# A change to a kernel

A Trainium2 kernel in raw Bass. Each change is traced through the code before it is run; then its result is given, and at the end why.

## The inputs

From the reference program:

~~~python
D_MODEL = 1024
BATCH = 1
SEQ = 512
DEPTH = 2
DEC_BATCH = 8
DEC_SEQ = 1
PAST_LEN = 1024
PAGE_SIZE = 128
N_A_LAYERS = DEPTH // 2
N_B_LAYERS = DEPTH - N_A_LAYERS
A_HEADS = 8
A_DK = D_MODEL // A_HEADS
A_DV = D_MODEL // A_HEADS
CONV_W = 4
CHUNK = 64
A_QKV = 2 * A_HEADS * A_DK + A_HEADS * A_DV
A_IN = A_QKV + A_HEADS * A_DV + 2 * A_HEADS
B_HEADS = 16
B_KV_HEADS = 4
B_HD = D_MODEL // B_HEADS
B_GROUP = B_HEADS // B_KV_HEADS
WINDOW = 128
BLOCK = 128
ROT_DIM = B_HD // 4
ROPE_THETA = 500000.0
D_FF = 2816
N_EXPERTS = 8
TOP_K = 2
D_FF_EXPERT = 1024
N_DENSE = (DEPTH + 1) // 2
N_MOE = DEPTH // 2
EPS = 1e-6
kernel_name = "yoco_gdn_swa_sink_moe_step"
~~~

The reference program's inputs, by name, type and shape:

~~~text
x_prompt: float32 [1, 512, 1024]
x_sample: float32 [8, 1, 1024]
state_conv: float32 [1, 8, 3, 3072]
state_delta: float32 [1, 8, 8, 128, 128]
cache_k_win: float32 [8, 128, 4, 64]
cache_v_win: float32 [8, 128, 4, 64]
a_norm: float32 [1, 1024]
a_w_in: float32 [1, 1024, 4112]
a_conv_w: float32 [1, 4, 3072]
a_A_log: float32 [1, 8]
a_dt_bias: float32 [1, 8]
a_o_norm: float32 [1, 128]
a_w_out: float32 [1, 1024, 1024]
kv_norm: float32 [1024]
w_kv: float32 [1024, 512]
k_norm: float32 [64]
b_norm: float32 [1, 1024]
b_w_q: float32 [1, 1024, 1024]
b_q_norm: float32 [1, 64]
b_sinks: float32 [1, 16]
b_w_o: float32 [1, 1024, 1024]
ffn_norm: float32 [2, 1024]
dense_w_gu: float32 [1, 1024, 5632]
dense_w_down: float32 [1, 2816, 1024]
moe_router: float32 [1, 1024, 8]
moe_router_b: float32 [1, 8]
moe_w_gu: float32 [1, 8, 1024, 2048]
moe_w_down: float32 [1, 8, 1024, 1024]
~~~

## The kernel

This version passes the check below. Parts that the changes do not touch are left out, as marked.

~~~python
from contextlib import ExitStack
import numpy as np
import concourse.bass as bass
from concourse import mybir
F32 = mybir.dt.float32
F32R = mybir.dt.float32r
I32 = mybir.dt.int32
ALU = mybir.AluOpType
ACT = mybir.ActivationFunctionType
AX = mybir.AxisListType.X
ds = bass.ds
D = 1024
KT = D // 128
TP, TS = 512, 8
NT = TP + TS
# ... lines 16 to 19 left out
NCH = TP // C
FF = 2816
NFF = FF // 128
NE, FE = 8, 1024
SLOTS = 160
BASE = 128
OVER = SLOTS - BASE
FAR = 65536
ROUNDS = -(-NT // SLOTS)
# ... lines 29 to 34 left out
WIDE = 16
CI, CONE, CU, CHALFEYE = (128 * i for i in range(4))
# ... lines 37 to 55 left out
VA, VKV, VB, VF, VO, VK, VQ = 0, 8, 16, 24, 40, 41, 42
# ... lines 57 to 64 left out
    at = i % 64
# ... lines 66 to 103 left out
    def __init__(self, eng, sem, base=0):
        self.eng, self.sem, self.base, self.k = eng, sem, base, 0
# ... lines 106 to 113 left out
def split_buffers(nc, ctx, name):
    return [ctx.enter_context(nc.sbuf_tensor(f"{name}_{part}", [128, KT, NT], F32R)) for part in ("hi", "lo")]
def placed(nc, name, shape, dt, at):
    return nc.alloc_sbuf_tensor_at(name, shape, dt, offset=at)
def shared_buffers(nc, ctx):
    c = Core()
    c.base = {}
    def sb(name, shape, dt=F32):
        c.base[name] = -(-nc.sbuf_base // 32) * 32
        return ctx.enter_context(nc.sbuf_tensor(name, shape, dt))
    c.sem = lambda name: nc.alloc_semaphore(name=name)
# ... lines 125 to 132 left out
    c.P = ctx.enter_context(nc.psum_tensor("P", [128, 8, 512], F32))
# ... lines 134 to 137 left out
def cols(c, at, n=128):
# ... lines 139 to 143 left out
def load_chunk(c, sp, number, s, src, wait=True):
# ... lines 145 to 160 left out
    for to, of in parts:
        sp.dma_start(to, of).then_inc(c.raw_loaded[s], 16)
# ... lines 163 to 171 left out
class Stream:
# ... lines 173 to 176 left out
    def piece(self, g, raw, *split):
# ... lines 178 to 180 left out
        to = lambda ap: ap.rearrange("p (k i g d) -> p k i g d", k=KT, i=2, g=2)[:, :, :, g]
# ... lines 182 to 184 left out
    def start(self, c, sp, wait=True):
# ... lines 186 to 200 left out
    def split_lo(self, nc, c, dve, i, j):
        dve.wait_ge(c.hi_done, self.number(i, j) + 1)
        for g in range(self.pieces):
            raw, hi, lo = self.piece(g, c.w_raw[:, j % 2], c.w_hi[:, j % 2], c.w_lo[:, j % 2])
            ins = nc.vector.tensor_tensor(lo, raw, hi.bitcast(F32), ALU.subtract)
        ins.then_inc(c.lo_done, 1)
# ... lines 207 to 216 left out
class Handover:
    def __init__(self, c, name, gain, x, rstd, late):
        self.gain, self.late = gain, late
# ... lines 220 to 225 left out
    def high(self, nc, c, act, k):
        nc.scalar.activation(self.x_hi[:, k], c.h[:, k], ACT.Copy, scale=self.factor(c, k)).then_inc(self.hi_ready, 1)
    def low(self, nc, c, dve, k):
        dve.wait_ge(self.hi_ready, k + 1)
        nc.vector.scalar_tensor_tensor(self.x_lo[:, k], c.h[:, k], self.factor(c, k), self.x_hi[:, k].bitcast(F32),
                                       ALU.mult, ALU.subtract).then_inc(self.lo_ready, 1)
# ... lines 232 to 262 left out
def load_phase(nc, c, io, L, st):
    xt, rows, crow, srow, junk = L.x_tokens, L.vector_rows, L.conv_rows, L.state_rows, L.square_junk
# ... lines 265 to 268 left out
    ab_cleared, L.ab_loaded = c.sem("gate_cleared"), c.sem("gate_loaded")
    ident = cols(c, CI)
    r = L.token_sums
    of_tokens = lambda t: c.P[:, 2 * t:2 * t + 2].rearrange("p b (k x) -> p (b k) x", k=KT // 2)
    with nc.Block() as block:
# ... lines 274 to 279 left out
        def _(sp):
# ... lines 281 to 287 left out
            for at, col in ((0, NQKV * 128 + D), (32, NQKV * 128 + D + AH)):
                sp.dma_start(L.ab_raw[:, :, at:at + AH], w_in[:, :, col:col + AH]).then_inc(L.ab_loaded, 16)
        @block.tensor
        def _(pe):
# ... lines 292 to 303 left out
            pe.transpose(c.P[:, 1, 0:NVEC], rows[0:NVEC, :], ident[0:NVEC, 0:NVEC]).then_inc(other, 1)
            pe.wait_ge(taken, 2)
            pe.transpose(c.P[:, 2, 0:96], crow[0:96, :], ident[0:96, 0:96]).then_inc(other, 1)
# ... lines 307 to 368 left out
def project_in_phase(nc, c, inward, st, L, ys, slot_tokens):
    sem = lambda s: c.sem(f"in_{s}")
# ... lines 371 to 378 left out
    with nc.Block() as block:
        @block.gpsimd
        def _(pool):
# ... lines 382 to 386 left out
            many = ROUNDS * NE * SLOTS * WIDE // 128
            pool.dma_start(slot_tokens.rearrange("(p a) w -> p (a w)", p=128), L.zeros[:, 0:many].bitcast(I32)).then_inc(cleared, 16)
# ... lines 389 to 412 left out
        def _(act):
# ... lines 414 to 433 left out
            nc.scalar.activation(L.ab_hi[:], L.ab_raw[:], ACT.Copy).then_inc(ab_hi_ready, 1)
# ... lines 435 to 453 left out
        def _(dve):
            dve.sem_inc(evacuated, 4)
# ... lines 456 to 481 left out
            nc.vector.tensor_tensor(L.ab_lo[:], L.ab_raw[:], L.ab_hi[:].bitcast(F32), ALU.subtract).then_inc(ab_lo_ready, 1)
# ... lines 483 to 518 left out
        ins = three_products(nc, out, w_hi[:, k], w_lo[:, k], c.x_hi[:, k], c.x_lo[:, k], k == 0, k == KT - 1)
# ... lines 520 to 522 left out
class Lane:
# ... lines 524 to 526 left out
        self.at = {who: 0 for who in steps}
# ... lines 528 to 532 left out
    def after(self, eng, i, **steps):
        if 0 <= i < NCH:
            for who, step in steps.items():
                eng.wait_ge(self.sems[who], i * len(self.steps[who]) + self.steps[who].index(step) + 1)
def delta_phase(nc, c, io, L, sp_next, early, split):
# ... lines 538 to 551 left out
    sem = lambda s: c.sem(f"delta_{s}")
# ... lines 553 to 558 left out
    L.s_stored, L.stored = s_stored, stored
    gates_pe, gates_dve = sem("gates_pe"), sem("gates_dve")
    ident, ones = cols(c, CI), cols(c, CONE)
    both = (0, 1)
    bank = lambda g, b: c.P[:, 4 * g + b].rearrange("p (h x) -> p h x", h=HL)
# ... lines 564 to 579 left out
    S = L.s_state
# ... lines 581 to 591 left out
    col = lambda i: L.s_col[:, 2 * i:2 * i + 2]
# ... lines 593 to 595 left out
    with nc.Block() as block:
# ... lines 597 to 616 left out
        def _(pool):
# ... lines 618 to 665 left out
                    chain[g].done(nc.gpsimd.tensor_tensor(big("S", g, n + 1), big("S", g, n), per_head(small("e_last", g, n)), ALU.mult),
                                  "pool", n, "S_dec")
# ... lines 668 to 674 left out
            def mask_deltas(k):
                pool.wait_ge(s_scored, 1)
                pool.wait_ge(s_scaled, 4)
                nc.gpsimd.tensor_tensor(d_mask[:, k], prod[:, k].unsqueeze(1).broadcast_to([128, TS, 128]),
                                        cols(c, CPLACE, TS).unsqueeze(2).broadcast_to([128, TS, 128]), ALU.mult).then_inc(s_masked, 1)
# ... lines 680 to 727 left out
        def _(pe):
# ... lines 729 to 736 left out
            def blocks(to, lhs, rhs):
# ... lines 738 to 774 left out
            def first(g, n):
# ... lines 776 to 987 left out
        def _(act):
# ... lines 989 to 1069 left out
            def sample_squares():
# ... lines 1071 to 1075 left out
                nc.scalar.activation(col(SO), col(SO), ACT.Sqrt, scale=1.0 / DK, bias=cols(c, CEPS, 1)).then_inc(s_rooted, 1)
# ... lines 1077 to 1130 left out
        def _(dve):
# ... lines 1132 to 1165 left out
            def first(g, n):
# ... lines 1167 to 1225 left out
            def sample_dots():
# ... lines 1227 to 1230 left out
                nc.vector.tensor_reduce(col(DOT), dots, AX, ALU.add).then_inc(s_given, 1)
            def sample_pads():
                dve.wait_ge(s_cleared, 3)
                for i, part in enumerate((1, 0)):
                    to = pads[i].rearrange("p (h b) j -> p h (b j)", b=TS)[:, :, ::TS + 1]
                    nc.vector.tensor_copy(to, tok(part)).then_inc(s_padded, 1)
            def sample_factors():
# ... lines 1238 to 1242 left out
                tt(col(C2), col(C2), col(DOT), ALU.mult).then_inc(s_scaled, 1)
            def sample_deltas():
# ... lines 1245 to 1248 left out
                tt(delta, delta, per_row(col(BETA)), ALU.mult).then_inc(s_scaled, 2)
                dve.wait_ge(s_scaled, 3)
                tt(prod, delta, per_row(col(SK)), ALU.mult).then_inc(s_scaled, 1)
# ... lines 1252 to 1255 left out
            def sample_norm():
                dve.wait_ge(s_rooted, 2)
                own_chain.link(nc.vector.reciprocal(col(SO), col(SO)))
                tt(out, out, per_row(col(SO)), ALU.mult).then_inc(s_scaled, 1)
# ... lines 1260 to 1392 left out
class Split:
    def __init__(self, c, src):
        self.src, self.hi_ready, self.low_ready = src, c.sem("split_hi_ready"), c.sem("split_low_ready")
    def high(self, nc, c, act, tiles):
        for k in tiles:
            nc.scalar.activation(c.x_hi[:, k], self.src[:, k], ACT.Copy).then_inc(self.hi_ready, 1)
    def wait_tile(self, c, pe, k):
        pe.wait_ge(self.low_ready, k + 1)
    def low(self, nc, c, dve, tiles):
        for k in tiles:
            dve.wait_ge(self.hi_ready, k + 1)
            nc.vector.tensor_tensor(c.x_lo[:, k], self.src[:, k], c.x_hi[:, k].bitcast(F32), ALU.subtract).then_inc(self.low_ready, 1)
def add_to_residual_phase(nc, c, name, st, sp_first, sp_next, split, onward, nxt):
    ready, evacuated = (c.sem(f"{name}_{s}") for s in ("ready", "evacuated"))
    with nc.Block() as block:
# ... lines 1408 to 1442 left out
        def _(dve):
            dve.sem_inc(evacuated, 4)
# ... lines 1445 to 1462 left out
def gate_up_tensor(nc, c, pe, number, at, ready, gate_read, up_read, j, norm=None):
# ... lines 1464 to 1476 left out
def dense_phase(nc, c, io, inward, st_gu, st_down, sp_next, L, onward, nxt, sems):
# ... lines 1478 to 1480 left out
    with nc.Block() as block:
# ... lines 1482 to 1498 left out
        def _(pe):
            def gu(i, first):
                for j in range(2):
                    if first and j == 1:
                        inward.sum_up(c, pe, 2)
                        pe.wait_ge(inward.mean_ready, 1)
                    gate_up_tensor(nc, c, pe, st_gu.number(i, j), i * 2 + j, ready, gate_read, up_read, j,
                                   inward if first and j == 0 else None)
# ... lines 1507 to 1521 left out
        def _(act):
# ... lines 1523 to 1525 left out
            def gu(i, first=False, last=False):
                for j in range(2):
# ... lines 1528 to 1531 left out
                    if first and j == 0:
# ... lines 1533 to 1536 left out
                    nc.scalar.activation(L.f_hi[:, i * 2 + j], L.sf[:, j], ACT.Copy).then_inc(f_hi_ready, 1)
            gu(0, first=True)
# ... lines 1539 to 1555 left out
        def _(dve):
            dve.sem_inc(gate_read, 2)
            dve.sem_inc(up_read, 2)
            dve.sem_inc(added, 2)
            for k in inward.late:
                inward.low(nc, c, dve, k)
            def gu(i, first=False, last=False):
                for j in range(2):
                    if last and j == 1:
                        st_down.split_lo(nc, c, dve, 0, 0)
                    else:
                        st_gu.split_lo(nc, c, dve, i, j + 1)
                    if first and j == 0:
# ... lines 1569 to 1577 left out
                    nc.vector.tensor_tensor(L.f_lo[:, i * 2 + j], L.sf[:, j], L.f_hi[:, i * 2 + j].bitcast(F32),
                                            ALU.subtract).then_inc(f_ready, 1)
            gu(0, first=True)
# ... lines 1581 to 1583 left out
            for q in range(chunks):
                if q + 1 < chunks:
                    st_down.split_lo(nc, c, dve, 0, q + 1)
                else:
                    nxt.split_lo(nc, c, dve, 0, 0)
# ... lines 1589 to 1595 left out
class ExpertChunks:
# ... lines 1597 to 1607 left out
        self.at = {what: m for m, what in enumerate(order)}
    def source(self, io, m):
# ... lines 1610 to 1612 left out
        half = slice(0, FE) if kind == "gate" else slice(FE, 2 * FE)
# ... lines 1614 to 1618 left out
    def split_hi(self, nc, act, r, m):
# ... lines 1620 to 1622 left out
        nc.scalar.activation(self.hi[m % 6], self.raw[s], ACT.Copy).then_inc(self.hi_done, 1)
    def split_lo(self, nc, dve, r, m):
        dve.wait_ge(self.hi_done, r * self.n + (m + 1))
        dve.wait_ge(self.used, r * self.n + (m + 3))
        nc.vector.tensor_tensor(self.lo[m % 6], self.raw[m % len(self.raw)], self.hi[m % 6].bitcast(F32),
                                ALU.subtract).then_inc(self.lo_done, 1)
# ... lines 1629 to 1632 left out
AHEAD = 5
def out_and_expert_phase(nc, c, io, L, st, xs, ys, slot_tokens):
    sem = lambda s: c.sem(f"moe_{s}")
    b_ready, added = sem("b_ready"), sem("added")
    (h_turned, h_copied, h_squared, gained, logits_ready, ms_ready, root_ready, rstd_ready, hs_ready, hs_stored, own, chosen_ready,
     counted, slots_ready, g_diff, g_exp, picked, indexed, index_ready, rel_ready) = (sem(s) for s in
        ("h_turned", "h_copied", "h_squared", "gained", "logits_ready", "ms_ready", "root_ready", "rstd_ready", "hs_ready",
         "hs_stored", "own", "chosen_ready", "counted", "slots_ready", "g_diff", "g_exp", "picked", "indexed", "index_ready",
         "rel_ready"))
    (round_open, passed, x_turned, x_scaled, xo_done, x_hi_done, x_lo_done, sg_done, f_done, f_turned, f_hi_done, f_lo_done,
     fo_done, y_act, y_dve, y_last, near_in, out_ready, stored) = (sem(s) for s in
# ... lines 1644 to 1649 stand in the diff
    NB = NCH + 1
    blocks = [(n, 128 if n < NCH else TS) for n in range(NB)]
    thirds = lambda ap: [ap[:, i * D:(i + 1) * D] for i in range(2)]
# ... lines 1653 to 1659 left out
    xg = [[x_hi[:, (2 * part + e) * KT * BASE:(2 * part + e + 1) * KT * BASE].rearrange("p (k s) -> p k s", k=KT) for e in range(2)]
          for part in range(2)]
    xg_hi, xg_lo = xg
    x_lo = c.x_lo[:].rearrange("p k t -> p (k t)").bitcast(F32)
    xr = [x_lo[:, e * D:(e + 1) * D] for e in range(2)]
    xr_over = [x_lo[0:OVER, (2 + e) * D:(3 + e) * D] for e in range(2)]
    x_f = c.pair[:].rearrange("p a t -> p (a t)")[:, 0:D]
    near = [x_lo[:, n * D:(n + 1) * D] for n in range(NCH)] + [x_f[0:TS]]
    far = [L.hs[0:rows, n] for n, rows in blocks]
    fo_t = c.scratch[:].rearrange("p a t -> p (a t)")[:, 0:256].rearrange("p (u s) -> p u s", u=2)
    of_k = lambda ap: ap.rearrange("p (k s) -> p k s", k=KT)
    wide = lambda bank: c.P[:, bank:bank + 2]
    flat2 = lambda ap: ap.rearrange("p (b f) -> p b f", b=2)
    gain = c.vec[:, VF + 8:VF + 8 + KT].unsqueeze(2)
    ident = cols(c, CI)
# ... lines 1675 to 1677 left out
    per_e = lambda ap: ap.unsqueeze(2).broadcast_to([128, NB, NE])
# ... lines 1679 to 1682 left out
    with nc.Block() as block:
        @block.sync
        def _(sp):
            st.rest(c, sp)
            bound = sp.alloc_register("sp_rounds")
            with sp.Fori(0, bound) as r:
                sp.sem_inc(round_open, 1)
                def store_y(e):
                    done = y_stored[e % 2] if e < NE - 1 else y_last
                    sp.wait_ge(y_act, r * NE + (e + 1))
                    sp.sem_inc(passed, 1)
                    if e < NE - 1:
                        sp.wait_ge(y_dve, r * (NE - 1) + (e + 1))
                        sp.sem_inc(passed, 1)
                    base = r * (NE * SLOTS) + e * SLOTS
                    sp.dma_start(ys[ds(base, BASE)], y_rows[e % 2][:, 0:D]).then_inc(done, 16)
                    for b in range(4):
                        sp.dma_start(ys[ds(base + BASE, OVER), b * 256:(b + 1) * 256],
                                     y_rows[e % 2][b * OVER:(b + 1) * OVER, D:D + 256]).then_inc(done, 16)
# ... lines 1702 to 1710 left out
                for done, n in ((y_stored[0], 320), (y_stored[1], 240), (y_last, 80)):
                    sp.wait_ge(done, r * n + n)
                    sp.sem_inc(passed, 1)
                load_bound(sp, bound)
            for n, rows in blocks:
                sp.wait_ge(out_ready, n + 1)
                to = io["y_prompt"][0, n * 128:(n + 1) * 128] if n < NCH else io["y_sample"].rearrange("b s d -> (b s) d")
                sp.dma_start(to, L.h_tok[0:rows, n]).then_inc(stored, 16)
            sp.wait_ge(stored, 16 * NB)
        @block.gpsimd
        def _(pool):
            pool.wait_ge(hs_stored, 16 * NB)
# ... lines 1723 to 1731 stand in the diff
                def read_table():
                    of_slot = slot_tokens[ds(r * (NE * SLOTS), NE * SLOTS)].rearrange("(e s) w -> s e w", e=NE)
                    pool.wait_ge(table_out, r * (32 * NB) + 32 * NB)
                    pool.sem_inc(passed, 1)
                    pool.dma_start(L.index[:, 2:NE], of_slot[0:BASE, 2:NE, 0], allow_slow_non_contiguous=True).then_inc(table_in, 16)
                    pool.dma_start(L.index[0:OVER, NE + 2:2 * NE], of_slot[BASE:SLOTS, 2:NE, 0], allow_slow_non_contiguous=True).then_inc(table_in, 16)
# ... lines 1738 to 1746 stand in the diff
                        pool.indirect_dma_start(out=slot_tokens[:, :],
                                                out_offset=bass.IndirectOffsetOnAxis(ap=row_of[0:rows, n:n + 1], axis=0),
# ... lines 1749 to 1758 stand in the diff
                    pool.sem_inc(passed, 1)
                for n, rows in blocks:
                    gather_y(near[n], L.lo_row, n, rows, near_in)
                pool.wait_ge(y_last, r * 80 + 80)
                pool.sem_inc(passed, 1)
                for n, rows in blocks:
                    gather_y(far[n], L.hi_row, n, rows, far_in[n])
                for n, rows in blocks:
                    pool.wait_ge(far_in[n], r * 16 + 16)
                    pool.sem_inc(passed, 1)
                pool.wait_ge(near_in, r * (16 * NB) + 16 * NB)
                pool.sem_inc(passed, 1)
                load_bound(pool, bound)
        @block.tensor
        def _(pe):
            pe.sem_inc(w.used, 8)
# ... lines 1775 to 1785 left out
            def turn_and_score(g):
# ... lines 1787 to 1789 left out
                for n, rows in blocks:
                    to = c.P[:, 4, n * 128:(n + 1) * 128] if n < NCH else c.P[0:rows, 5, 0:128]
                    ins = pe.transpose(to, c.h[:, g, n * 128:n * 128 + rows], ident)
# ... lines 1793 to 1795 left out
                for n, rows in (blocks[0], blocks[NCH], *blocks[1:NCH]):
# ... lines 1797 to 1804 left out
            pe.wait_ge(chosen_ready, 1)
            pe.matmul(c.P[:, 7, 0:NB * NE], cols(c, CU), flat(chosen), start=True, stop=False)
            pe.wait_ge(chosen_ready, 2)
# ... lines 1808 to 1830 stand in the diff
                        pe.transpose(c.P[:, bank + t // 4, t % 4 * 128:t % 4 * 128 + 128], sg[:, t * 128:(t + 1) * 128], ident)
                    for u in range(2):
                        ins = pe.transpose(c.P[:, over, 256 + u * 128:256 + (u + 1) * 128],
                                           sg[:, FE + u * 128:FE + (u + 1) * 128], ident)
                    ins.then_inc(f_turned, 1)
                def products(kind, e, p, bank, over, at, hi, lo, extra):
# ... lines 1837 to 1848 left out
                    def more(used):
                        for t in pair:
                            m = w.at[kind, e, t]
                            pe.wait_ge(w.lo_done, r * w.n + (m + 1))
                            for b in range(4):
                                ins = pe.matmul(c.P[b * OVER:(b + 1) * OVER, over, at:at + 256], extra(t),
# ... lines 1855 to 1864 left out
                        yield
                def project(kind, e, p, bank, at):
                    return products(kind, e, p, bank, 6, at, xg_hi[e % 2], xg_lo[e % 2], lambda t: L.xo[:, e % 2, t])
# ... lines 1868 to 1883 stand in the diff
                                pe.wait_ge(y_dve, r * (NE - 1) + (e - 1))
                            turn_f(e - 1, 4, 7)
                    for p in range(4):
# ... lines 1887 to 1893 left out
                    if e:
                        pe.wait_ge(f_lo_done, r * NE + e)
                        pe.wait_ge(fo_done, r * NE + e)
                        for p in range(4):
                            for _ in down(e - 1, p, 4, 7, L.f_hi, L.f_lo, fo_t):
                                if p == 0 and e < NE - 1:
                                    pe.wait_ge(xo_done, r * NE + (e + 2))
                            if e == NE - 1 and p == 1:
                                turn_f(e, 0, 6)
                pe.wait_ge(f_lo_done, r * NE + NE)
                pe.wait_ge(fo_done, r * NE + NE)
                for p in range(4):
# ... lines 1906 to 1911 stand in the diff
            nc.scalar.activation(L.table[:], cols(c, CONE, 1), ACT.Sqrt)
            def squares(g):
                act.wait_ge(h_copied, g + 1)
                for n, rows in blocks:
                    at = slice(g * 128, (g + 1) * 128)
# ... lines 1917 to 1930 left out
            for n in range(NB + 1):
                if n < NB:
                    rows = blocks[n][1]
                    nc.scalar.activation(L.hs[0:rows, n], L.h_tok[0:rows, n], ACT.Copy,
                                         scale=rstd[0:rows, n:n + 1]).then_inc(hs_ready, 1)
                if n:
                    rows = blocks[n - 1][1]
                    act.wait_ge(hs_ready, n)
                    act.dma_start(xs[(n - 1) * 128:(n - 1) * 128 + rows], L.hs[0:rows, n - 1]).then_inc(hs_stored, 16)
            act.wait_ge(g_diff, 1)
            nc.scalar.activation(g2, g2, ACT.Exp).then_inc(g_exp, 1)
            nc.scalar.activation(L.table[:], cols(c, CONE, 1), ACT.Silu)
            act.wait_ge(b_ready, KT)
# ... lines 1944 to 1958 stand in the diff
                        w.wait_used(act, r, m)
                        if e:
                            act.wait_ge(f_turned, r * NE + e)
                        nc.scalar.activation(flat2(sg[:, 0:FE]), wide(0), ACT.Silu)
                        nc.scalar.activation(sg[:, FE:FE + 256], c.P[:, 6, 0:256], ACT.Silu).then_inc(sg_done, 1)
                    if kind == "down" and q == KT - 1:
# ... lines 1965 to 1967 left out
                        if e < NE - 1:
                            nc.scalar.activation(y_rows[e % 2][:, 0:512], c.P[:, 4], ACT.Copy).then_inc(y_act, 1)
                        else:
                            nc.scalar.activation(flat2(y_rows[e % 2][:, 0:D]), wide(2), ACT.Copy)
                            nc.scalar.activation(y_rows[e % 2][:, D:D + 256], c.P[:, 6, 0:256], ACT.Copy).then_inc(y_act, 1)
                    if m + AHEAD < w.n:
                        w.split_hi(nc, act, r, m + AHEAD)
                    if (kind, q) == ("gate", 3) and e:
                        high_f(e - 1, 4, L.f_hi[:])
                    if (kind, q) == ("up", 3) and e < NE - 1:
                        high_x(e + 1)
                    if (kind, e, q) == ("down", NE - 2, 3):
                        high_f(NE - 1, 0, xg_hi[0])
                load_bound(act, bound)
        @block.vector
        def _(dve):
            chain = Chain(dve, own)
            tt = lambda to, a, b, op: chain.link(nc.vector.tensor_tensor(to, a, b, op))
            ts = lambda to, a, s0, s1, *ops: chain.link(nc.vector.tensor_scalar(to, a, s0, s1, *ops))
            stt = lambda to, a, s, b, o0, o1: chain.link(nc.vector.scalar_tensor_tensor(to, a, s, b, o0, o1))
            reduce = lambda to, a, op: chain.link(nc.vector.tensor_reduce(to, a, AX, op))
            chain.link(nc.vector.memset(L.r_sum[:], float(D)))
            chain.link(nc.vector.memset(L.r_work[:], 0.0))
            nc.vector.tensor_copy(L.token_ids[:], cols(c, CTOK, NB).unsqueeze(2).broadcast_to([128, NB, WIDE]))
            nc.vector.tensor_copy(L.token_hi[:], cols(c, CTOK, NB).unsqueeze(2).broadcast_to([128, NB, 2]))
            nc.vector.tensor_tensor(L.router[:], L.router[:], gain.broadcast_to([128, KT, NE]), ALU.mult).then_inc(gained, 1)
            def take(g):
                dve.wait_ge(h_turned, g + 1)
                at = slice(g * 128, (g + 1) * 128)
                nc.vector.tensor_copy(L.h_tok[:, 0:NCH, at], c.P[:, 4].rearrange("p (n f) -> p n f", n=NCH))
                nc.vector.tensor_copy(L.h_tok[0:TS, NCH, at], c.P[0:TS, 5, 0:128]).then_inc(h_copied, 1)
            for g in range(KT):
                if g % 2 == 0 and g < KT - 2:
                    st.split_lo(nc, c, dve, 0, g // 2 + 1)
# ... lines 2002 to 2014 left out
            for n, rows in blocks:
# ... lines 2016 to 2019 left out
            number = cols(c, CEXP, NE).unsqueeze(1).broadcast_to([128, NB, NE])
# ... lines 2021 to 2033 left out
            dve.sem_inc(chosen_ready, 1)
# ... lines 2035 to 2037 left out
            dve.sem_inc(chosen_ready, 1)
            nc.vector.tensor_tensor(g2, m2, m1, ALU.subtract).then_inc(g_diff, 1)
# ... lines 2040 to 2045 left out
            stt(slots, cand, float(SLOTS * (NE - 1)), slots, ALU.mult, ALU.add)
            stt(tmp, chosen, float(FAR), slots, ALU.mult, ALU.add)
            stt(flat(rel), flat(tmp), -float(FAR + 1), cols(c, CFIRST, NB * NE), ALU.add, ALU.subtract)
            def pick(e):
# ... lines 2050 to 2062 stand in the diff
            reduce(most, c.P[:, 6, 64:64 + NE], ALU.max)
            ts(more, most, float(SLOTS), 1.0, ALU.is_gt, ALU.add)
            for r in range(2, ROUNDS):
                if r < ROUNDS - 1:
                    stt(more, most, float(SLOTS * r), more, ALU.is_gt, ALU.add)
                else:
                    nc.vector.scalar_tensor_tensor(L.rounds[:], most, float(SLOTS * r), more, ALU.is_gt, ALU.add)\
                        .then_inc(slots_ready, 1)
# ... lines 2071 to 2083 stand in the diff
                    dve.wait_ge(f_hi_done, r * NE + (e + 1))
# ... lines 2085 to 2101 stand in the diff
                        w.wait_used(dve, r, m)
                        dve.wait_ge(sg_done, r * NE + (e + 1))
                        nc.vector.tensor_tensor(flat2(sg[:, 0:FE]), flat2(sg[:, 0:FE]), wide(2), ALU.mult)
                        nc.vector.tensor_tensor(sg[:, FE:FE + 256], sg[:, FE:FE + 256], c.P[:, 6, 256:512],
# ... lines 2106 to 2112 left out
                    if m + AHEAD < w.n:
                        w.split_lo(nc, dve, r, m + AHEAD)
                    if (kind, q) == ("gate", 4) and e:
                        low_f(e - 1, 4, 7, L.f_hi[:], L.f_lo[:], fo_t.rearrange("p u s -> p (u s)"))
                    if kind == "up" and e < NE - 1:
                        if q == 3:
                            low_x(e + 1)
                        if q == 4:
# ... lines 2121 to 2131 stand in the diff
            chain.link(nc.vector.reciprocal(g1, g1))
            tt(g2, g2, g1, ALU.mult)
            tt(one, one, per_e(g1), ALU.mult)
# ... lines 2135 to 2145 left out
            for n, rows in blocks:
# ... lines 2147 to 2150 left out
            for n, rows in blocks:
# ... lines 2152 to 2170 left out
def score(nc, c, pe, L, i):
    blk, j, _ = place_of(i)
    keys = 128 * tiles_of(i)
    to = score_bank(c, i)
    for g in range(2):
        pe.matmul(to[:, 2 * g:2 * g + 2], L.ident_r[:], L.mask_r[:, :, 256 - keys:256], start=True, stop=False)
    for t in range(2):
        for g in range(2):
            rows = slice(g * HD, g * HD + HD)
            ins = pe.matmul(to[:, 2 * g + t], L.q[rows, first_tile(i) + t, blk * 128:(blk + 1) * 128],
# ... lines 2181 to 2184 left out
        self.nc, self.c, self.L = nc, c, L
# ... lines 2186 to 2196 left out
        nc, L = self.nc, self.L
# ... lines 2198 to 2214 left out
def project_phase(nc, c, io, inward, other, st_kv, st_q, nxt, sp_next, L):
    sem = lambda s: c.sem(f"kvq_{s}")
# ... lines 2217 to 2219 left out
    L.sinks_ready, L.cache_stored, L.v_in, L.r_in = sem("sinks_ready"), sem("cache_stored"), v_in, small_in
    L.weights = Weights(nc, c, L)
    L.turned_q = turned
    L.scored, mask_ready, L.one_q, blank = sem("scored"), sem("mask_ready"), sem("one_q"), sem("blank")
# ... lines 2224 to 2233 left out
    ident = cols(c, CI)
# ... lines 2235 to 2238 left out
    with nc.Block() as block:
        @block.sync
        def _(sp):
            sp.dma_start(L.sinks[:], io["b_sinks"].broadcast_to([128, BH])).then_inc(small_in, 16)
            sp.dma_start(L.router[:], io["moe_router"][0].rearrange("(k p) e -> p k e", p=128)).then_inc(small_in, 16)
            sp.dma_start(L.r_bias[:], io["moe_router_b"].broadcast_to([128, NE])).then_inc(small_in, 16)
# ... lines 2245 to 2259 left out
        def _(pool):
# ... lines 2261 to 2268 left out
            nc.gpsimd.tensor_tensor(c.w_lo[:, 0], c.w_raw[:, 0], c.w_hi[:, 0].bitcast(F32), ALU.subtract).then_inc(c.lo_done, 1)
            attend_on_gpsimd(pool)
        @block.tensor
        def _(pe):
# ... lines 2273 to 2276 left out
            def side_work(name):
# ... lines 2278 to 2285 left out
                elif name in ("cache0", "cache1"):
                    pe.wait_ge(k_in, 16)
                    for i in range(8):
                        b, j = i // 2 + 4 * int(name[-1]), i % 2
                        ins = pe.transpose(c.P[:, 6 + i // 4, i % 4 * 128:i % 4 * 128 + 128], L.k_cache[:, b, j * 128:(j + 1) * 128], ident)
                elif name == "v":
                    pe.wait_ge(evacuated, N_KV)
                    for blk in range(NCH):
                        for j in range(2):
                            ins = pe.transpose(c.P[:, 6 + blk // 2, blk % 2 * 256 + j * 128:blk % 2 * 256 + j * 128 + 128],
                                               L.kv[:, 2 + j, blk * 128:(blk + 1) * 128], ident)
# ... lines 2297 to 2300 left out
                elif name == "k_rows":
                    pe.wait_ge(turned, 2)
                    for j in range(2):
                        pe.transpose(c.P[:, 6, j * 128:(j + 1) * 128], L.kv[:, j, TP - WIN:TP], ident)
                    for part in range(2):
                        for j in range(2):
                            ins = pe.transpose(c.P[0:TS, 7, part * 256 + j * 128:part * 256 + (j + 1) * 128], L.kv[:, 2 * part + j, TP:NT], ident)
# ... lines 2308 to 2349 left out
        def _(act):
# ... lines 2351 to 2393 left out
            nc.scalar.activation(L.mask_r[:], cols(c, CMASK, 256).unsqueeze(1).broadcast_to([128, 2, 256]), ACT.Copy).then_inc(mask_ready, 1)
# ... lines 2395 to 2417 left out
        def _(dve):
# ... lines 2419 to 2469 left out
            nc.vector.tensor_copy(L.ident_r[:], ident).then_inc(mask_ready, 1)
# ... lines 2471 to 2512 left out
            finish_q7(slice(0, TP)).then_inc(turned, 1)
            attend_on_vector(dve)
def attend_parts(nc, c, L):
    sem = lambda s: c.sem(f"attend_{s}")
# ... lines 2517 to 2525 left out
    at, blocks = place_of, tiles_of
# ... lines 2527 to 2530 left out
    ident = cols(c, CI)
# ... lines 2532 to 2536 left out
    def on_tensor(pe):
# ... lines 2538 to 2577 left out
        def one_turn():
            pe.wait_ge(one_p, 1)
            pe.transpose(a[:, 0:128], p[:, 0:128], ident)
            pe.transpose(b2[0:TS, 0:128], p[:, 136:144], ident).then_inc(one_ready, 1)
# ... lines 2582 to 2590 left out
        def one_turn_back():
            pe.wait_ge(one_picked, 1)
            pe.transpose(a[:, 0:128], p[:, 0:128], ident).then_inc(one_ready, 1)
# ... lines 2594 to 2602 left out
    def on_scalar(act):
        def take_turned(i):
# ... lines 2605 to 2607 left out
            nc.scalar.activation(L.probs_t[:, i % 2, 0], c.P[:, 4], ACT.Copy).then_inc(placed_act, 1)
        def high(u):
            act.wait_ge(valued, 2 * u + 2)
            nc.scalar.activation(c.x_hi[x_at(u)], out(u), ACT.Copy).then_inc(out_hi, 1)
# ... lines 2612 to 2615 left out
        def one_copy():
            act.wait_ge(one_ready, 2)
            nc.scalar.activation(pT[:].rearrange("p (b w) -> p b w", b=2)[:, :, 0:128].rearrange("p b (c r) -> p b c r", c=4)[:, :, :, 0:BH],
                                 a[:, 0:128].rearrange("p (c b h) -> p b c h", c=4, b=2), ACT.Copy).then_inc(one_copied, 1)
            nc.scalar.activation(new_pT[0:TS], b2[0:TS, 0:128], ACT.Copy).then_inc(one_copied, 1)
        def one_high():
            act.wait_ge(one_ready, 4)
            for g in range(2):
                nc.scalar.activation(by_tile(c.x_hi, g), of_one(g), ACT.Copy).then_inc(one_hi, 1)
# ... lines 2625 to 2636 left out
    def on_vector(dve):
# ... lines 2638 to 2647 left out
        def low(u):
            dve.wait_ge(out_hi, u + 1)
            nc.vector.tensor_tensor(c.x_lo[x_at(u)], out(u), c.x_hi[x_at(u)].bitcast(F32), ALU.subtract).then_inc(out_lo, 1)
        def one_limit():
# ... lines 2652 to 2655 left out
            nc.vector.tensor_tensor(st[:, 2:3], L.sink_rows[:], st[:, 0:1], ALU.subtract).then_inc(one_max, 1)
# ... lines 2657 to 2697 left out
def decoder_step(nc, io):
# ... lines 2699 to 2711 left out
    xs = nc.dram_tensor("token_rows", [NT, D], F32).ap()
    ys = nc.dram_tensor("expert_out", [ROUNDS * NE * SLOTS, D], F32).ap()
    slot_tokens = nc.dram_tensor("slot_tokens", [ROUNDS * NE * SLOTS, WIDE], I32).ap()
    with ExitStack() as whole:
        c = shared_buffers(nc, whole)
        before = nc.snapshot_sems()
        L = Layer()
        def alloc(ctx, tag="", **shapes):
            return [ctx.enter_context(nc.sbuf_tensor(name + tag, shape, F32R if name.endswith(("_hi", "_lo")) else F32))
                    for name, shape in shapes.items()]
        nothing = lambda sp: None
        with ExitStack() as layer_a:
# ... lines 2724 to 2728 left out
            def based(name, shape):
                c.base[name] = -(-nc.sbuf_base // 32) * 32
                return layer_a.enter_context(nc.sbuf_tensor(name, shape, F32))
# ... lines 2732 to 2817 left out
        L.router, L.r_bias = alloc(whole, router=[128, KT, NE], r_bias=[128, NE])
        cosg_at = -(-nc.sbuf_base // 32) * 32
        L.cosg, L.rotg = alloc(whole, cosg=[128, NT], rotg=[128, 128])
# ... lines 2821 to 2835 left out
        with ExitStack() as ctx:
# ... lines 2837 to 2867 left out
            L.index = ctx.enter_context(nc.sbuf_tensor("index", [128, 2 * NE], I32))
# ... lines 2869 to 2879 left out
def kernel(**inputs):
# ... lines 2881 to 2886 left out
    for name in _INS:
        a = _np.ascontiguousarray(given[name])
        arrays[f"in_{name}_dram"] = a
        io[name] = nc.dram_tensor(f"in_{name}_dram", a.shape, F32, kind="ExternalInput").ap()
    for i, (name, shape) in enumerate(_OUTS):
        io[name] = nc.dram_tensor(f"out_{i}_dram", shape, F32, kind="ExternalOutput").ap()
# ... lines 2893 to 2895 left out
~~~

## The check

Each version is built for the chip and then run in the instruction-level simulator with its race detector on. The run must end, and the outputs must be finite and agree with the reference within bounds. A version can fail by a data race, a semaphore race, a deadlock, NaN or inf, wrong values, a read of memory that it has not written, or a refusal by the build. The simulator fills memory that was never written with NaN and refuses most reads of bytes that still belong to an earlier tile.

## Change 1, to the kernel above

~~~diff
--- before.py
+++ after.py
@@ -1644,6 +1644,7 @@
         ("round_open", "passed", "x_turned", "x_scaled", "xo_done", "x_hi_done", "x_lo_done", "sg_done", "f_done", "f_turned",
          "f_hi_done", "f_lo_done", "fo_done", "y_act", "y_dve", "y_last", "near_in", "out_ready", "stored"))
     x_loaded = [sem("x_loaded0"), sem("x_loaded1")]
+    xo_loaded, xo_turned = [sem("xo_loaded0"), sem("xo_loaded1")], sem("xo_turned")
     table_out, table_in = sem("table_out"), sem("table_in")
     y_stored = [sem("y_stored0"), sem("y_stored1")]
     far_in = [sem(f"far_in{n}") for n in range(NCH + 1)]
@@ -1723,9 +1724,13 @@
             bound = pool.alloc_register("pool_rounds")
             with pool.Fori(0, bound) as r:
                 def gather_x(e):
-                    for to, at in ((xr[e % 2], L.index[:, e:e + 1]), (xr_over[e % 2], L.index[0:OVER, NE + e:NE + e + 1])):
-                        pool.indirect_dma_start(out=to, out_offset=None, in_=xs[:, :],
-                                                in_offset=bass.IndirectOffsetOnAxis(ap=at, axis=0)).then_inc(x_loaded[e % 2], 16)
+                    pool.indirect_dma_start(out=xr[e % 2], out_offset=None, in_=xs[:, :],
+                                            in_offset=bass.IndirectOffsetOnAxis(ap=L.index[:, e:e + 1], axis=0))\
+                        .then_inc(x_loaded[e % 2], 16)
+                def gather_over(e):
+                    pool.indirect_dma_start(out=xr_over[e % 2], out_offset=None, in_=xs[:, :],
+                                            in_offset=bass.IndirectOffsetOnAxis(ap=L.index[0:OVER, NE + e:NE + e + 1], axis=0))\
+                        .then_inc(xo_loaded[e % 2], 16)
                 def gather_y(to, at, n, rows, done):
                     pool.indirect_dma_start(out=to, out_offset=None, in_=ys[:, :],
                                             in_offset=bass.IndirectOffsetOnAxis(ap=at[0:rows, n:n + 1], axis=0)).then_inc(done, 16)
@@ -1738,9 +1743,12 @@
                     pool.wait_ge(table_in, r * 32 + 32)
                     pool.sem_inc(passed, 1)
                 for e in range(2):
-                    pool.wait_ge(index_ready, r * 2 + (e + 1))
+                    pool.wait_ge(index_ready, r * 4 + (2 * e + 1))
                     pool.sem_inc(passed, 1)
                     gather_x(e)
+                    pool.wait_ge(index_ready, r * 4 + (2 * e + 2))
+                    pool.sem_inc(passed, 1)
+                    gather_over(e)
                 pool.wait_ge(slots_ready, 1)
                 for row_of in (L.lo_row, L.hi_row):
                     for n, rows in blocks:
@@ -1749,10 +1757,11 @@
                                                 in_=L.token_ids[0:rows, n], in_offset=None).then_inc(table_out, 16)
                 read_table()
                 for e in range(2, NE):
-                    pool.wait_ge(x_turned, r * NE + (e - 1))
+                    pool.wait_ge(xo_turned, r * NE + (e - 1))
                     pool.sem_inc(passed, 1)
                     gather_x(e)
-                pool.wait_ge(x_turned, r * NE + NE)
+                    gather_over(e)
+                pool.wait_ge(xo_turned, r * NE + NE)
                 pool.sem_inc(passed, 1)
                 for done, n in ((y_stored[0], 320), (y_stored[1], 240)):
                     pool.wait_ge(done, r * n + n)
@@ -1808,23 +1817,28 @@
             pe.matmul(c.P[:, 7, 0:NB * NE], cols(c, CONE), flat(past), start=False, stop=True).then_inc(counted, 1)
             pe.matmul(c.P[:, 6, 64:64 + NE], cols(c, CONE), past[:, NCH], start=True, stop=False)
             pe.matmul(c.P[:, 6, 64:64 + NE], cols(c, CONE), chosen[:, NCH], start=False, stop=True).then_inc(counted, 1)
+            def index(e, bank, picks):
+                pe.wait_ge(picked, picks)
+                for first, many, to in ((0, BASE, bank), (BASE, OVER, bank - 1)):
+                    for n, rows in blocks:
+                        ins = pe.matmul(c.P[0:many, to, 0:2], L.pick_hi[0:rows, e, n, first:first + many],
+                                        L.token_hi[0:rows, n], start=(n == 0), stop=(n == NCH))
+                    ins.then_inc(indexed, 1)
+            index(0, 5, 1)
             bound = pe.alloc_register("pe_rounds")
             with pe.Fori(0, bound) as r:
-                def index(e, bank, at):
-                    pe.wait_ge(picked, r * 2 + (e + 1))
-                    for first, many, col in ((0, BASE, 2 * at), (BASE, OVER, 2 * at + 2)):
-                        for n, rows in blocks:
-                            ins = pe.matmul(c.P[0:many, bank, col:col + 2], L.pick_hi[0:rows, e % 2, n, first:first + many],
-                                            L.token_hi[0:rows, n], start=(n == 0), stop=(n == NCH))
-                    ins.then_inc(indexed, 1)
                 def turn_x(e):
-                    pe.wait_ge(x_loaded[e % 2], r * 128 + 32 * (e // 2 + 1))
+                    pe.wait_ge(x_loaded[e % 2], r * 64 + 16 * (e // 2 + 1))
                     for k in range(KT):
-                        pe.transpose(c.P[:, k // 4, k % 4 * 128:k % 4 * 128 + 128], xr[e % 2][:, k * 128:(k + 1) * 128], ident)
+                        ins = pe.transpose(c.P[:, k // 4, k % 4 * 128:k % 4 * 128 + 128], xr[e % 2][:, k * 128:(k + 1) * 128], ident)
+                        if k % 4 == 3:
+                            ins.then_inc(x_turned, 1)
+                    pe.wait_ge(xo_loaded[e % 2], r * 64 + 16 * (e // 2 + 1))
+                    pe.sem_inc(passed, 1)
                     for k in range(KT):
                         ins = pe.transpose(c.P[:, 7, 256 + k * OVER:256 + (k + 1) * OVER],
                                            xr_over[e % 2][:, k * 128:(k + 1) * 128], ident[0:OVER, 0:OVER])
-                    ins.then_inc(x_turned, 1)
+                    ins.then_inc(xo_turned, 1)
                 def turn_f(e, bank, over):
                     pe.wait_ge(f_done, r * NE + (e + 1))
                     for t in range(FE // 128):
@@ -1868,16 +1882,20 @@
                 def down(e, p, bank, over, hi, lo, fo):
                     return products("down", e, p, bank, over, 0, hi, lo, lambda t: fo[:, t % 2, t // 2 * OVER:(t // 2 + 1) * OVER])
                 pe.wait_ge(round_open, r + 1)
-                index(0, 2, 0)
-                index(1, 3, 0)
+                index(1, 3, r * 2 + 2)
                 turn_x(0)
                 for e in range(NE):
-                    pe.wait_ge(x_lo_done, r * NE + (e + 1))
-                    pe.wait_ge(xo_done, r * NE + (e + 1))
+                    pe.wait_ge(x_lo_done, r * (NE + 1) + (e + 2 if e else 1))
+                    if e:
+                        pe.wait_ge(xo_done, r * NE + (e + 1))
                     for p in range(4):
+                        if e == 0 and p == 2:
+                            pe.wait_ge(x_lo_done, r * (NE + 1) + 2)
                         for _ in project("gate", e, p, 0, 0):
                             if p == 0 and e:
                                 pe.wait_ge(f_done, r * NE + e)
+                            if p == 0 and e == 0:
+                                pe.wait_ge(xo_done, r * NE + 1)
                         if p == 1 and e:
                             if e >= 2:
                                 pe.wait_ge(y_act, r * NE + (e - 1))
@@ -1906,6 +1924,9 @@
                     for _ in down(NE - 1, p, 2, 6, xg_hi[0], xg_lo[0], L.xo[:, 0].rearrange("p k s -> p (k s)")
                                   .rearrange("p (u s) -> p u s", u=2)):
                         pass
+                pe.wait_ge(y_act, r * NE + (NE - 1))
+                pe.sem_inc(passed, 1)
+                index(0, 5, r * 2 + 3)
                 load_bound(pe, bound)
         @block.scalar
         def _(act):
@@ -1944,15 +1965,19 @@
             bound = act.alloc_register("act_rounds")
             with act.Fori(0, bound) as r:
                 def high_x(e):
-                    act.wait_ge(x_scaled, r * NE + (e + 1))
+                    act.wait_ge(x_scaled, r * (NE + 1) + (e + 2))
                     nc.scalar.activation(xg_hi[e % 2], of_k(x_f), ACT.Copy).then_inc(x_hi_done, 1)
+                def high_first(at, n):
+                    act.wait_ge(x_scaled, r * (NE + 1) + n)
+                    nc.scalar.activation(xg_hi[0][:, at], of_k(x_f)[:, at], ACT.Copy).then_inc(x_hi_done, 1)
                 def high_f(e, bank, to):
                     act.wait_ge(f_turned, r * NE + (e + 1))
                     nc.scalar.activation(to.rearrange("p (b t) s -> p b (t s)", b=2), wide(bank), ACT.Copy).then_inc(f_hi_done, 1)
                 act.wait_ge(round_open, r + 1)
                 for m in range(AHEAD):
                     w.split_hi(nc, act, r, m)
-                high_x(0)
+                high_first(slice(0, 4), 1)
+                high_first(slice(4, KT), 2)
                 for m in range(w.n):
                     kind, e, q = w.order[m]
                     if (kind, q) == ("gate", KT - 1):
@@ -2050,13 +2075,18 @@
                 shape = [128, NB, SLOTS]
                 nc.vector.tensor_tensor(L.pick_hi[:, e % 2], cols(c, CIOTA, SLOTS).unsqueeze(1).broadcast_to(shape),
                                         rel[:, :, e:e + 1].broadcast_to(shape), ALU.is_equal).then_inc(picked, 1)
+            def take_index(e, bank, done):
+                dve.wait_ge(indexed, done)
+                nc.vector.tensor_copy(L.index[:, e:e + 1], c.P[:, bank, 0:1]).then_inc(index_ready, 1)
+                dve.wait_ge(indexed, done + 1)
+                nc.vector.tensor_copy(L.index[0:OVER, NE + e:NE + e + 1], c.P[0:OVER, bank - 1, 0:1]).then_inc(index_ready, 1)
             pick(0)
-            pick(1)
             stt(kept, chosen, -float(FAR), slots, ALU.mult, ALU.add)
             reduce(lo_slot, kept, ALU.min)
             reduce(hi_slot, tmp, ALU.max)
             ts(L.lo_row[:], lo_slot, float(FAR), None, ALU.add)
             ts(L.hi_row[:], hi_slot, -float(FAR), None, ALU.add)
+            take_index(0, 5, 1)
             dve.wait_ge(counted, 2)
             most, more = m1[:, 0:1], m1[:, 1:2]
             dve.wait_ge(g_diff, 1)
@@ -2071,13 +2101,16 @@
             bound = dve.alloc_register("dve_rounds")
             with dve.Fori(0, bound) as r:
                 def low_x(e):
-                    dve.wait_ge(x_turned, r * NE + (e + 1))
+                    dve.wait_ge(x_turned, r * (2 * NE) + (2 * e + 2))
                     nc.vector.tensor_tensor(of_k(x_f), wide(0).rearrange("p b (k s) -> p (b k) s", k=4),
                                             gain.broadcast_to([128, KT, BASE]), ALU.mult).then_inc(x_scaled, 1)
+                    over_x(e)
+                def over_x(e):
+                    dve.wait_ge(xo_turned, r * NE + (e + 1))
                     nc.vector.tensor_tensor(L.xo[:, e % 2], c.P[:, 7, 256:512].rearrange("p (k s) -> p k s", k=KT),
                                             gain.broadcast_to([128, KT, OVER]), ALU.mult).then_inc(xo_done, 1)
                 def lower_x(e):
-                    dve.wait_ge(x_hi_done, r * NE + (e + 1))
+                    dve.wait_ge(x_hi_done, r * (NE + 1) + (e + 2))
                     nc.vector.tensor_tensor(xg_lo[e % 2], of_k(x_f), xg_hi[e % 2].bitcast(F32),
                                             ALU.subtract).then_inc(x_lo_done, 1)
                 def low_f(e, bank, over, hi, lo, fo):
@@ -2085,17 +2118,27 @@
                     rows = lambda ap: ap.rearrange("p (b t) s -> p b (t s)", b=2)
                     nc.vector.tensor_tensor(rows(lo), wide(bank), rows(hi.bitcast(F32)), ALU.subtract).then_inc(f_lo_done, 1)
                     nc.vector.tensor_copy(fo, c.P[:, over, 256:512]).then_inc(fo_done, 1)
-                def take_index(e, bank):
-                    dve.wait_ge(indexed, r * 2 + (e + 1))
-                    nc.vector.tensor_copy(L.index[:, e:e + 1], c.P[:, bank, 0:1])
-                    nc.vector.tensor_copy(L.index[0:OVER, NE + e:NE + e + 1], c.P[0:OVER, bank, 2:3]).then_inc(index_ready, 1)
+                def low_first(at, n):
+                    dve.wait_ge(x_turned, r * (2 * NE) + n)
+                    nc.vector.tensor_tensor(of_k(x_f)[:, at], c.P[:, n - 1].rearrange("p (k s) -> p k s", k=4),
+                                            gain[:, at].broadcast_to([128, 4, BASE]), ALU.mult).then_inc(x_scaled, 1)
+                def lower_first(at, n):
+                    dve.wait_ge(x_hi_done, r * (NE + 1) + n)
+                    nc.vector.tensor_tensor(xg_lo[0][:, at], of_k(x_f)[:, at], xg_hi[0][:, at].bitcast(F32),
+                                            ALU.subtract).then_inc(x_lo_done, 1)
                 dve.wait_ge(round_open, r + 1)
-                take_index(0, 2)
-                take_index(1, 3)
-                for m in range(AHEAD):
+                pick(1)
+                for m in range(3):
                     w.split_lo(nc, dve, r, m)
-                low_x(0)
-                lower_x(0)
+                first_half, second_half = slice(0, 4), slice(4, KT)
+                low_first(first_half, 1)
+                low_first(second_half, 2)
+                lower_first(first_half, 1)
+                over_x(0)
+                lower_first(second_half, 2)
+                for m in range(3, AHEAD):
+                    w.split_lo(nc, dve, r, m)
+                take_index(1, 3, r * 4 + 3)
                 for m in range(w.n):
                     kind, e, q = w.order[m]
                     if (kind, q) == ("up", KT - 1):
@@ -2121,11 +2164,11 @@
                             lower_x(e + 1)
                     if (kind, e, q) == ("down", NE - 2, 4):
                         low_f(NE - 1, 0, 6, xg_hi[0], xg_lo[0], L.xo[:, 0].rearrange("p k s -> p (k s)"))
-                dve.wait_ge(indexed, r * 2 + 2)
+                dve.wait_ge(indexed, r * 4 + 4)
                 nc.vector.tensor_scalar(flat(rel), flat(rel), -float(NE * SLOTS), None, ALU.add).then_inc(rel_ready, 1)
                 dve.wait_ge(rel_ready, r + 1)
                 pick(0)
-                pick(1)
+                take_index(0, 5, r * 4 + 5)
                 load_bound(dve, bound)
             dve.wait_ge(g_exp, 1)
             ts(g1, g2, 1.0, None, ALU.add)
~~~

### Trace

1. Hunks in order.
 - New semaphores `xo_loaded[2]`, `xo_turned`.
 - `gather_x` is split into `gather_x` (128 rows, `x_loaded`) and `gather_over` (32 rows, `xo_loaded`).
 - The pool waits on `index_ready` at four values a round, and on `xo_turned` instead of `x_turned`.
 - PE `index` moves before the loop, with banks 5 and 4 for e=0 and 3 and 2 for e=1. `turn_x` increments `x_turned` twice and `xo_turned` once.
 - The PE loop start, the gate waits for e=0 and a new `index(0, 5, ...)` at the round's end.
 - ACT `high_first` in halves.
 - DVE: `take_index` before the loop, `pick(1)` inside it, `low_first`, `lower_first`, `over_x`, a reordered `split_lo`, and a new tail.

2. Counts, round by round.
 - `x_turned`: 2 × 8 = 16 a round. `low_x(e)` waits `r*16 + 2e+2`; e=1 gives 4, e=7 gives 16.
 - `xo_turned`: 8 a round; pool e=2 waits 1, e=7 waits 6, then 8.
 - `x_scaled`, `x_hi_done`, `x_lo_done`: two firsts plus e=1..7 make 9. `high_x(e)` and `lower_x(e)` wait e+2, so 3 for e=1 and 9 for e=7. PE waits 1, then 2 at p=2, then e+2.
 - `xo_done`: `over_x(0)` plus seven from `low_x`, still 8.
 - `x_loaded` and `xo_loaded`: four gathers per parity, 64 a round; waits are 16, 32, 48, 64.
 All agree.

3. Index counts. `picked` is 1 before the loop, `r*2+2` after `pick(1)`, `r*2+3` after the tail `pick(0)`. `indexed` is 2 before the loop, `4r+4` after `index(1,...)`, `4r+6` after the tail. DVE waits 1 and 2, then 4r+3 and 4r+4, then 4r+5 and 4r+6. `index_ready` follows the same pattern, and the pool waits 4r+1 to 4r+4. In round 1 the first is 5, which the tail of round 0 supplies. Each semaphore has one incrementing engine, and the DMA semaphores have one gather in flight each.

4. Deadlock at the round's start? PE: `index(1, 3, r*2+2)` needs `pick(1)`, DVE's first instruction there. `turn_x(0)` needs the pool's two gathers for e=0, which need only index_ready 4r+2, already issued. DVE then needs `x_turned` and ACT's `high_first`. ACT first runs five `split_hi`, while DVE has run only three `split_lo`. Can chunk 4's raw buffer wait for a later `split_lo`? With more than four raw buffers chunk 4 takes one that no earlier chunk of the round holds. `self.raw[m % len(self.raw)]` indicates several, but the length and loader are in left-out lines. PE's p=1 needs chunk 3's low, which DVE issues after `lower_first` and `over_x`; those wait only on ACT and the already issued `turn_x(0)`. `take_index(1, ...)` has its matmuls issued earlier. No cycle shows.

5. Does the pool's e=1 wait loop back? It needs `take_index(1, 3, ...)`, behind `over_x(0)`, which needs `gather_over(0)`, issued before. At the tail, DVE `pick(0)` precedes PE `index(0, 5, r*2+3)`, which precedes DVE `take_index(0, 5, ...)`. The order is linear.

6. Banks in the first half. `low_first(…, 1)` reads bank 0 after the k=3 transpose, while PE writes bank 1; `low_first(…, 2)` reads bank 1 while PE writes bank 7; `over_x` reads bank 7 after `xo_turned`. Gate writes banks 0 and 1 after `x_lo_done` ≥ 1. Could `low_first(…, 2)` still be reading bank 1? DVE issues it before `lower_first(first_half, 1)`, and the Trainium skill's PSUM page calls the VectorE queue strict FIFO. `lower_first` also waits on ACT's copy. That closes.

7. Banks of the index. Both 128-row and 32-row groups now have their own bank, and `indexed` is incremented per group, so DVE reads bank 5 while PE writes bank 4, and 3 while 2. An earlier same-bank arrangement with these two increments would have collided; this one does not. Before the loop, banks 4 and 5 held the turned h; `take(g)` reads them on DVE well before `pick(0)`, on which PE waits. Banks 2 and 3 in a later round held expert 7's output, read by ACT before `y_act`; SP's stores follow and `round_open` opens only after `y_last`, which PE waits for.

8. When are banks 2 and 3 next written? By up for e=0. DVE's `take_index(1, ...)` comes before the main loop, whose `split_lo(m + AHEAD)` supplies chunks 5 on; the up chunks (from `w.order`, left out, presumably 8 on) need those `lo_done` values, so the read precedes them in the DVE queue.

9. Tail: banks 4 and 5 held expert 6's output. Bank 4 is read by ACT with `y_act` count 7, and PE waits `r * NE + (NE - 1)`. Is bank 5 read elsewhere? The DVE copy ending in `y_dve` is in left-out lines, but it lies in DVE's main loop, before `pick(0)`, and `picked` ≥ 2r+3 covers it. ACT's last copy reads banks 2, 3 and 6, apart from 4 and 5.

10. SBUF reuse.
 - `xr` and `xr_over`: refilled after `xo_turned`, the last transpose of `turn_x(e-2)`; MATMULs complete in order.
 - `L.index` columns 0 and NE: rewritten at the tail after `indexed` 4r+5, hence after PE passed both load waits of `turn_x(0)`. Columns 1 and NE+1 are rewritten by `take_index(1, ...)` in the next round, hence after PE passed both load waits of `turn_x(1)`.
 - `pick_hi` half 0: its reader finished at `indexed` 4r+2. Half 1 finished at 4r+4. `rel` is shifted only after `pick(1)` has been consumed.
 - `x_f`, `xg_hi[0]`, `L.xo[:, 0]`: the next round's writers follow `turn_x(0)`, which PE issues after `down(NE-1)`; the near gather into `x_f[0:TS]` ends before the pool's next gathers.

11. Is a half of x used before it exists? Gate p=0,1 cover tiles 0 to 3 if `pair` is (2p, 2p+1); its definition is left out, but p runs over 4 and KT is 8. p=2 waits for the second half. `xo` is read by `more`; the wait sits at the generator's yield, where the existing `f_done` wait protects bank 6, so the overflow products come after it. The exact yield lines are left out.

12. Values: round 0 uses the unshifted rel for both picks; the tail shifts by NE*SLOTS before `pick(0)`, and the next `pick(1)` uses that same shift. The index e=0 or 1 replaces `e % 2` without change. On the last round the tail writes an index no one uses.

13. Legality: `gain[:, at]` is [128,4,1] broadcast to [128,4,128], matching the bank viewed as k=4. The inputs of `low_first` are one PSUM tensor and one SBUF tensor. All engines reach the memories they use.

14. Weighing: no count, bank or reuse fault was found. The riskiest access is the tail `index(0, 5, ...)` over banks 4 and 5, closed by `pe.wait_ge(y_act, r * NE + (NE - 1))` together with the `picked` wait. What remains is the unseen raw buffer count and generator body. The forecast is a pass.

Verdict before the run: it passes the check (chance of passing: 84 in 100).

### Result

The version passed the check. It also gave the right result on a Trainium2 chip.

## Why change 1 passed

A near version failed with a data race:

~~~text
PsumBankConflict: PSUM bank conflict (core 0): DVE READ(P) and the earlier PE WRITE(P) both use PSUM bank 5, partitions 0-31, and nothing orders them: the earlier instruction is PE instruction #8300 and engine DVE is only synchronized with PE instructions through #8296.
Prior Instruction I-11785 :  PE Matmult out=[dt.float32@P_set+2562:[[4096, 32], [1, 2]]] in=[dt.float32r@token_hi_moe_set+6:[[10, 128], [1, 2]], dt.float32r@pick_hi_moe_set+608:[[1600, 128], [1, 32]]] start_tensor_calc=False stop_tensor_calc=False tile_size=(128, 32) tile_position=(0, 0) 
[cut]
~~~

From that version to this one:

~~~diff
--- before.py
+++ after.py
@@ -1820,7 +1820,7 @@
             def index(e, bank, picks):
                 pe.wait_ge(picked, picks)
-                for first, many, col in ((0, BASE, 0), (BASE, OVER, 2)):
+                for first, many, to in ((0, BASE, bank), (BASE, OVER, bank - 1)):
                     for n, rows in blocks:
-                        ins = pe.matmul(c.P[0:many, bank, col:col + 2], L.pick_hi[0:rows, e, n, first:first + many],
+                        ins = pe.matmul(c.P[0:many, to, 0:2], L.pick_hi[0:rows, e, n, first:first + many],
                                         L.token_hi[0:rows, n], start=(n == 0), stop=(n == NCH))
                     ins.then_inc(indexed, 1)
@@ -1925,4 +1925,6 @@
                                   .rearrange("p (u s) -> p u s", u=2)):
                         pass
+                pe.wait_ge(y_act, r * NE + (NE - 1))
+                pe.sem_inc(passed, 1)
                 index(0, 5, r * 2 + 3)
                 load_bound(pe, bound)
@@ -2078,5 +2080,5 @@
                 nc.vector.tensor_copy(L.index[:, e:e + 1], c.P[:, bank, 0:1]).then_inc(index_ready, 1)
                 dve.wait_ge(indexed, done + 1)
-                nc.vector.tensor_copy(L.index[0:OVER, NE + e:NE + e + 1], c.P[0:OVER, bank, 2:3]).then_inc(index_ready, 1)
+                nc.vector.tensor_copy(L.index[0:OVER, NE + e:NE + e + 1], c.P[0:OVER, bank - 1, 0:1]).then_inc(index_ready, 1)
             pick(0)
             stt(kept, chosen, -float(FAR), slots, ALU.mult, ALU.add)
~~~

The weakest place is the split hand-over in `index` and `take_index`. `ins.then_inc(indexed, 1)` now fires after each group, so DVE's `tensor_copy` of the 128-row result may start while PE still issues the 32-row group. `for first, many, to in ((0, BASE, bank), (BASE, OVER, bank - 1))` keeps this right: the second group goes to bank 4 (or 2), the first is read from bank 5 (or 3).

The near version wrote both groups to one bank. Its message shows a PE write at `P_set+2562`, which is 5 × 512 + 2: bank 5, column 2. The operand offset 608 is 3 × 160 + 128, the fourth block's matmul of the overflow group for e = 0. DVE was synchronized only through #8296, four matmuls before #8300. The DVE read is likely `c.P[:, bank, 0:1]`; the message does not print it. Different columns do not help: the PSUM page and the message both go by bank and quadrant.

Bank 4 is newly written at the tail, after ACT reads expert 6's output there. `pe.wait_ge(y_act, r * NE + (NE - 1))` orders that; its removal alone is not run.

The trace in hindsight. The forecast was right. Step 7 decided it: with both groups starting at partition 0 and no wait between DVE's read and PE's second group, one increment per group needs one bank per group, and the near version's message bears this out. Step 9 rightly closes bank 4 with the `y_act` wait.

Step 3 is false in "Each semaphore has one incrementing engine": `passed` is incremented by SP, the pool and PE. No printed line waits on `passed`, so nothing follows from it. Read as widely, "the DMA semaphores have one gather in flight each" is false too: `near_in` takes one gather per block, issued with no wait between them. The pool waits for all of them with `pool.wait_ge(near_in, r * (16 * NB) + 16 * NB)`, and for `x_loaded` and `xo_loaded` the words hold.

Step 4 rests on the unprinted length of `self.raw`, step 8 on the unprinted `w.order`, step 9 on the left-out copy behind `y_dve`, and step 11 on the left-out body of `products`. The pass settles these doubts for the checked inputs in the simulator, and the chip run gave the right result.

To carry over. When one completion increment is split so that VectorE reads the first matmul group while TensorE writes the next, check that the two groups lie in different PSUM banks or quadrants. For each bank newly written, find the wait on its previous reader.
